# A change to a kernel

A Trainium2 kernel in Tile. Each change is traced through the code before it is run; then its result is given, and at the end why.

## The inputs

From the reference program:

~~~python
D_MODEL = 1024
BATCH = 1
SEQ = 512
DEPTH = 1
CHUNK = 64
CONV_WIDTH = D_MODEL
CONV_K = 31
LRU_WIDTH = D_MODEL
LRU_HEADS = 8
LRU_HEAD_DIM = LRU_WIDTH // LRU_HEADS
LRU_CONV_K = 4
LRU_C = 8.0
N_BRANCH = 2
N_EXPERTS = 32
TOP_K = 4
D_EXPERT = D_MODEL
SWIGLU_LIMIT = 7.0
SWIGLU_ALPHA = 1.702
MOE_BLOCK = 128
LN_EPS = 1e-5
DEEPNORM_ALPHA = (2.0 * DEPTH) ** 0.25
DEEPNORM_BETA = (8.0 * DEPTH) ** -0.25
IN_COLS = 2 * CONV_WIDTH + 2 * LRU_WIDTH + N_BRANCH * D_MODEL
kernel_name = 'hybrid_conv_rglru_moe_block'
_first_inputs = setup_inputs
~~~

The reference program's inputs, by name, type and shape:

~~~text
x: float32 [1, 512, 1024]
c: float32 [1, 1024]
w_ada: float32 [1, 1024, 6144]
b_ada: float32 [1, 6144]
w_in: float32 [1, 1024, 6144]
b_in: float32 [1, 6144]
w_cv_dw: float32 [1, 31, 1024]
b_cv_dw: float32 [1, 1024]
ln_cv_g: float32 [1, 1024]
ln_cv_b: float32 [1, 1024]
w_cv_out: float32 [1, 1024, 1024]
w_lru_conv: float32 [1, 4, 1024]
b_lru_conv: float32 [1, 1024]
w_lru_a: float32 [1, 8, 128, 128]
b_lru_a: float32 [1, 1024]
w_lru_x: float32 [1, 8, 128, 128]
b_lru_x: float32 [1, 1024]
lru_lambda: float32 [1, 1024]
w_lru_out: float32 [1, 1024, 1024]
w_o: float32 [1, 1024, 1024]
b_o: float32 [1, 1024]
ln1_g: float32 [1, 1024]
ln1_b: float32 [1, 1024]
w_router: float32 [1, 1024, 32]
b_router: float32 [1, 32]
w_up: float32 [1, 32, 1024, 2048]
b_up: float32 [1, 32, 2048]
w_down: float32 [1, 32, 1024, 1024]
b_down: float32 [1, 32, 1024]
ln2_g: float32 [1, 1024]
ln2_b: float32 [1, 1024]
~~~

## The kernel

This version passes the check below. Parts that the changes do not touch are left out, as marked.

~~~python
import math
from contextlib import ExitStack
import concourse.bass as bass
import concourse.tile as tile
from concourse import mybir
from concourse._compat import with_exitstack
FT = mybir.dt.float32
FR = mybir.dt.float32r
BF = mybir.dt.bfloat16
I32 = mybir.dt.int32
U32 = mybir.dt.uint32
AF = mybir.ActivationFunctionType
OP = mybir.AluOpType
ET = mybir.EngineType
D = 1024
S = 512
P = 128
NT = S // P
KD = D // P
E = 32
TOPK = 4
CK = 31
LK = 4
EPS = 1e-5
ALPHA = 2.0 ** 0.25
UNIT = 256
NU = 39
NC40 = 40
EC = 512
CUT = 2
DL = 18
R_RAW = 11
POOL_AT = 1536
SWIGLU_ALPHA = 1.702
GLU_MAX = 7.0 / (1.0 + math.exp(-7.0 * SWIGLU_ALPHA))
PC = {}
_n = 0
for _name, _cnt in (("b_ada", 48), ("b_in", 48), ("w_dw", 8 * CK), ("b_dw", 8), ("lncv_g", 8), ("lncv_b", 8),
                    ("w_lc", 8 * LK), ("b_lc", 8), ("b_la", 8), ("b_lx", 8), ("lam", 8)):
    PC[_name] = _n
    _n += _cnt
NPC = _n
ROWS = {"c": 0, "b_o": 1, "ln1_g": 2, "ln1_b": 3}
def bcast(ap, off, n, parts=P):
    return bass.AP(tensor=ap.tensor, offset=ap.offset + off, ap=[[0, parts], [1, n]])
def plan_steps():
    out = []
    for w in PLAN.split():
        w, _, n = w.partition("+")
        k = w.rstrip("0123456789")
        out.append((k, int(w[len(k):]), int(n or 0)))
# ... lines 52 to 55 left out
def tile_hybrid_block(ctx, tc, A, out, dbg=None):
    nc = tc.nc
    V, SC, G, PE, SP = nc.vector, nc.scalar, nc.gpsimd, nc.tensor, nc.sync
    dbg = dbg or {}
    const = ctx.enter_context(tc.tile_pool(name="const", bufs=1))
    dram = ctx.enter_context(tc.tile_pool(name="dram", bufs=1, space=bass.MemoryType.DRAM))
# ... lines 62 to 64 left out
    ident = const.tile([P, P], FT, name="ident")
# ... lines 66 to 69 left out
    R = {}
    main = ctx.enter_context(tc.tile_pool(name="main", bufs=1))
    mixer(ctx, tc, A, const, main, ident, eps, mod, u2_d, h_d, y_d, R, dbg)
    SP.dma_start(ln2, A["ln2"])
    experts(tc, A, ident, R, u2_d, h_d, y_d)
    final(tc, const, ident, eps, mod[:, 40:48], ln2[:, :8], ln2[:, 8:], R["raw"], y_d, out)
def mixer(ctx, tc, A, const, main, ident, eps, mod, u2_d, h_d, y_d, R, dbg):
    nc = tc.nc
    V, SC, G, PE, SP = nc.vector, nc.scalar, nc.gpsimd, nc.tensor, nc.sync
    st = ExitStack()
    cst = ExitStack()
    first = ctx.enter_context(tc.tile_pool(name="first", bufs=1))
    bm0 = first.tile([P, 1536], FT, name="bm0", tag="bm")
    gt0 = first.tile([P, NT, P], FT, name="gt0", tag="gt")
    xg = [first.tile([P, D], FT, name=f"xg{i}") for i in range(2)]
    cvp = cst.enter_context(tc.tile_pool(name="cvp", bufs=1))
# ... lines 86 to 89 left out
    jp = main.tile([P, 2048], I32, name="jp", tag="h8", bufs=10)[:, :P]
    G.iota(jp, pattern=[[1, P]], base=0, channel_multiplier=-1)
    V.tensor_scalar(ident, jp, 0.0, None, op0=OP.is_equal)
    def pcol(name, i, n=1):
        return pc[:, PC[name] + i:PC[name] + i + n]
    mmp = st.enter_context(tc.tile_pool(name="mmp", bufs=3, space=bass.MemoryType.PSUM))
    trp = st.enter_context(tc.tile_pool(name="trp", bufs=2, space=bass.MemoryType.PSUM))
    def h8(name, dt=FT):
        return main.tile([P, 2048], dt, name=name, tag="h8", bufs=10)
    half = [slice(0, 512), slice(512, D)]
    scratch = {"pr": [bm0[:, c] for c in half], "sg": [bm0[:, D:], gt0.rearrange("p t n -> p (t n)"),
                                                    cvp.tile([P, 512], FT, name="sg")],
               "t2": [xg[1][:, c] for c in half], "m": [x[:, c] for x in xg for c in half]}
    scratch["pr"] = [scratch[n][i] for i in range(2) for n in ("pr", "t2")]
    scratch["sq"] = [bm0[:, c] for c in half] + scratch["t2"] + scratch["sg"]
    turns = {}
    def t2(name, dt=FT):
        if name in ("yh", "yo", "gx"):
            return cvp.tile([P, 512], dt, name=name, tag="yo", bufs=4)
        tag = {"pr": "pr", "sg": "sg", "gb": "sg", "m": "m", "sq": "sq"}.get(name, "t2")
        turns[tag] = turns.get(tag, -1) + 1
        return scratch[tag][turns[tag] % len(scratch[tag])]
    def cvslot(name):
        return cvp.tile([P, CK - 1 + S], FT, name=name, tag="cv", bufs=10)
    first_banks = [0]
    def psum():
        first_banks[0] += 1
        if first_banks[0] in (4, 5):
            return mmp.tile([P, 512], FT, name="mm", tag="xa", bufs=2)
        return mmp.tile([P, 512], FT, name="mm")
    late = iter([("ada", i) for i in range(8, 24)])
    def lates(n):
        return [x for _, x in zip(range(n), late)]
    steps = plan_steps()
    of = {"li": 8, "lg": 12, "cg": 4, "cv": 0, "gb": 20, "ma": 16}
    seq = []
    for kind, i, n in steps:
        if kind in of:
            seq.append(("in", of[kind] + i))
        elif kind in ("lo", "co"):
            seq.append((kind, i))
        elif kind == "gates" and i == 0:
            seq.append(("lru", 0))
        seq += lates(n)
    early = seq[:2]
    lead = [early[int(x[1])] if x[0] == "w" else ("ada", int(x)) for x in "0 w0 4 1 5 w1 2 6 3 7".split()]
    seq = lead + seq[2:]
    seq += [("o", i) for i in range(4)]
    at = {x: i for i, x in enumerate(seq)}
    src = {"ada": lambda i: A["w_ada"][256 * i:256 * i + 256, :].rearrange("(a p) k -> p a k", p=P),
           "in": lambda i: A["w_in"][i], "lru": lambda i: A["w_lru"], "lo": lambda i: A["w_lru_out"][i],
           "co": lambda i: A["w_cv_out"][i], "o": lambda i: A["w_o"][i]}
    raws, splits = {}, {}
    lwh = main.tile([P, 2048], FR, name="lwh", tag="lw", bufs=2)
    lwl = main.tile([P, 2048], FR, name="lwl", tag="lw", bufs=2)
    loaded = [0]
    def load_to(n):
        while loaded[0] < min(n, len(seq)):
            kind, i = seq[loaded[0]]
            t = h8("raw") if (kind, i) in early else main.tile([P, 2048], FT, name="raw", tag="raw", bufs=3)
# ... lines 150 to 153 left out
    def split(kind, i, hi=None, lo=None):
        if (kind, i) in splits:
            return
        n = at[kind, i]
        load_to(n + 1)
        raw = raws.pop((kind, i))
        if kind == "lru":
            hi, lo = lwh, lwl
        hi = hi if hi is not None else main.tile([P, 2048], FR, name="whi", tag="whi", bufs=2)
        lo = lo if lo is not None else main.tile([P, 2048], FR, name="wlo", tag="wlo", bufs=2)
        SC.copy(hi, raw)
        c = EC if (kind, i) in early else 2048 if kind == "lo" or kind == "in" and (i < 8 or i >= 20) else POOL_AT
        V.tensor_sub(lo[:, :c], raw[:, :c], hi[:, :c])
        if c < 2048:
            G.tensor_sub(lo[:, c:], raw[:, c:], hi[:, c:])
        splits[kind, i] = (hi, lo)
        follow(n)
# ... lines 171 to 198 left out
        (wh, wl), (xh, xl) = w, x
        PE.matmul(ps, wh, xh, start=start, stop=False)
        PE.matmul(ps, wh, xl, start=False, stop=False)
        PE.matmul(ps, wl, xh, start=False, stop=stop)
    def cols(kind, i, j, mv):
        hi, lo = splits[kind, i]
        hi, lo = hi.rearrange("p (k n) -> p k n", k=KD), lo.rearrange("p (k n) -> p k n", k=KD)
        ps = psum()
# ... lines 207 to 215 left out
    xs = [h8(f"x{i}") for i in range(2)]
# ... lines 217 to 234 left out
        SC.activation(x, x, AF.Identity, bias=nb, scale=r)
# ... lines 236 to 243 left out
        SC.activation(u, pt, AF.Identity, bias=mod[:, k:k + 1], scale=mod[:, 8 + k:9 + k])
# ... lines 245 to 313 left out
    def lru_gates(g):
        wh, wl = lwh.rearrange("p (h n) -> p h n", h=8), lwl.rearrange("p (h n) -> p h n", h=8)
# ... lines 316 to 372 left out
    def conv_ops_pool(t):
# ... lines 374 to 378 left out
        def tap(k):
            pr = t2("pr")
            SC.activation(pr, ya[t][:, k:k + S], AF.Copy, scale=pcol("w_dw", t * CK + k))
            G.tensor_add(acc[t][:, :S], acc[t][:, :S], pr)
# ... lines 383 to 385 left out
    def cv_gate(c):
        ahead("in", 4 + c)
        for j in range(2):
            ps = cols("in", 4 + c, j, uT)
            sg[2 * c + j] = t2("sg")
            SC.activation(sg[2 * c + j], ps, AF.Sigmoid, bias=pcol("b_in", 8 + 2 * c + j))
    def cv_val(c):
        ahead("in", c)
        for j in range(2):
# ... lines 395 to 398 left out
            V.scalar_tensor_tensor(ya[t][:, CK - 1:], ps, pcol("b_in", t), sg[t], op0=OP.add, op1=OP.mult)
            if t not in pool_t:
                qd.append(conv_ops_dve(t))
            else:
                qp.append(conv_ops_pool(t))
    gb_tb = {}
    gbs = {}
    def gate_b(c):
        ahead("in", 20 + c)
        for j in range(2):
# ... lines 409 to 411 left out
            SC.activation(gbs[t], ps, AF.Sigmoid, bias=pcol("b_in", 40 + t))
    def lru_out(c):
        ahead("lo", c)
        for j in range(2):
# ... lines 416 to 418 left out
            ps = cols("lo", c, j, yl)
            V.tensor_mul(gb_tb[t // 4][:, (t % 4) * 512:(t % 4 + 1) * 512], ps, gbs[t])
    gam = {}
    def merge_a(c):
        ahead("in", 16 + c)
        for j in range(2):
# ... lines 425 to 428 left out
            SC.activation(gam[t // 4][:, (t % 4) * 512:(t % 4 + 1) * 512], ps, AF.Sigmoid, bias=pcol("b_in", 32 + t))
# ... lines 430 to 435 left out
    def gelu(g):
        with tc.issue_after(lrug[g]["i"].ins):
            SC.activation(lrug[g]["lg"], lrug[g]["lg"], AF.Gelu_apprx_tanh)
        ql.append(lru_rec(g))
    ln = {}
    def conv_norm(i):
        if i == 0:
# ... lines 443 to 445 left out
            parts = [acc[t][:, :S] for t in range(8)]
            for a, b in ((0, 2), (1, 3)):
                v = t2("sq")
                G.tensor_add(v, parts[a], parts[b])
                parts[a], parts[b] = v, None
            parts = [v for v in parts if v is not None]
            for i, v in enumerate(parts):
                PE.matmul(ln["s"], ones.to_broadcast([P, P]), v, start=i == 0, stop=i == len(parts) - 1)
            for t in range(8):
                V.scalar_tensor_tensor(acc[t][:, :S], ln["s"], -1.0 / D, acc[t][:, :S], op0=OP.mult, op1=OP.add)
        elif i == 1:
            ps = psum()
            for t in range(0, 8, 2):
# ... lines 459 to 462 left out
                PE.matmul(ps, ones.to_broadcast([P, P]), a, start=t == 0, stop=t == 6)
            rs = ln["r"] = t2("rs")
            SC.activation(rs, ps, AF.Sqrt, bias=eps, scale=1.0 / D)
            V.reciprocal(rs, rs)
        else:
            for t in range(8):
                V.tensor_mul(acc[t][:, :S], acc[t][:, :S], ln["r"])
                SC.activation(acc[t][:, :S], acc[t][:, :S], AF.Silu, bias=pcol("lncv_b", t), scale=pcol("lncv_g", t))
    ql = []
    do = {"li": lru_in, "lg": lru_gate, "gates": gates, "gelu": gelu, "cg": cv_gate, "cv": cv_val, "gb": gate_b, "lo": lru_out,
          "ma": merge_a, "ln": conv_norm}
    for kind, i, _ in steps:
# ... lines 475 to 480 left out
        if kind in of or kind == "lo":
# ... lines 482 to 485 left out
    for t in range(8):
        c = slice((t % 4) * 512, (t % 4 + 1) * 512)
        SC.copy(cvx[t // 4][0][:, c], acc[t][:, :S])
# ... lines 489 to 492 left out
    def cv_out(c):
        ahead("co", c)
        for j in range(2):
            t = 2 * c + j
            x = slice((t % 4) * 512, (t % 4 + 1) * 512)
# ... lines 498 to 501 left out
            SC.copy(mx[t // 4][0][:, x], m)
            V.tensor_sub(mx[t // 4][1][:, x], m, mx[t // 4][0][:, x])
            if "m" in dbg:
                SP.dma_start(dbg["m"][t * P:(t + 1) * P, :], m)
    zero = main.tile([P, 2048], FT, name="zero", tag="lw", bufs=2)[:, :D]
    G.memset(zero, 0.0)
    SP.dma_start(y_d.rearrange("(t p) d -> p t d", p=P), zero[:, None, :].to_broadcast([P, NT, D]))
    V.tensor_add(mod[:, 16:48], mod[:, 16:48], pcol("b_ada", 16, 32))
    V.tensor_scalar(mod[:, 32:40], mod[:, 32:40], 1.0, None, op0=OP.add)
    cst.close()
    hst = ExitStack()
    hp = hst.enter_context(tc.tile_pool(name="hp", bufs=1))
    rA, rB = (main.tile([P, 2048], FT, name=n, tag="lw", bufs=2) for n in ("rA", "rB"))
    g1, gb, l1g, l1b = rA[:, :D], rA[:, D:], rB[:, :D], rB[:, D:]
    def row_of(dst, j0):
        for a in range(2):
            pt = trp.tile([P, 512], FT, name="tr")
            for j in range(4):
                PE.transpose(pt[:, j * P:(j + 1) * P], mod[:, j0 + 4 * a + j:j0 + 4 * a + j + 1].to_broadcast([P, P]),
                             ident)
            SC.copy(dst[:, a * 512:(a + 1) * 512], pt)
    ts = [hp.tile([P, D], FT, name=f"t{T}") for T in range(NT)]
    wo = []
    def out_weights(i):
        load_to(at["o", i] + 1)
        v = raws["o", i].rearrange("p (k n) -> p k n", k=2)
        G.tensor_mul(v, v, g1[:, None, :].to_broadcast([P, 2, D]))
        split("o", i, *([h8("woh", FR), h8("wol", FR)] if i >= 2 else []))
        wo.append(splits["o", i])
    cv_out(0)
    row_of(g1, 16)
    SP.dma_start(gb, bcast(A["rows"], ROWS["b_o"] * D, D))
    G.tensor_mul(gb, gb, g1)
    cv_out(1)
    for T in range(NT):
        SP.dma_start(ts[T], A["x"][T * P:(T + 1) * P, :])
        SC.activation(ts[T], ts[T], AF.Copy, scale=ALPHA)
        G.tensor_add(ts[T], ts[T], gb)
    SP.dma_start(l1g, bcast(A["rows"], ROWS["ln1_g"] * D, D))
    SP.dma_start(l1b, bcast(A["rows"], ROWS["ln1_b"] * D, D))
# ... lines 542 to 545 left out
    R.update(router(tc, A, const, first, hp, ident, mod, psum, trp, dbg))
    rC = main.tile([P, 2048], FT, name="rC", tag="raw", bufs=3)
    sc2, sh2 = rC[:, :D], rC[:, D:]
    hTs = main.tile([P, 2048], FT, name="hTs", tag="raw", bufs=3)
    junk = main.tile([P, 2048], FT, name="junk", tag="raw", bufs=3)
    row_of(sc2, 32)
    row_of(sh2, 24)
    xacc = [mmp.tile([P, 512], FT, name=f"xa{i}", tag="xa", bufs=2) for i in range(2)]
    gt = first.tile([P, NT, P], FR, name="gt")
    def hproj(T):
        t, ma = ts[T], const.tile([P, 5], FT, name=f"ma{T}")
        ps = [psum() for _ in range(2)]
        for kk in range(4):
            for n in range(2):
                for k in (2 * kk, 2 * kk + 1):
                    c = slice(n * 512, (n + 1) * 512)
                    wh, wl = (w.rearrange("p (k n) -> p k n", k=2)[:, k % 2, c] for w in wo[kk])
                    mh, ml = (m.rearrange("p (k n) -> p k n", k=4)[:, k % 4, T * P:(T + 1) * P] for m in mx[k // 4])
                    PE.matmul(ps[n], mh, wh, start=k == 0, stop=False)
                    PE.matmul(ps[n], mh, wl, start=False, stop=False)
                    PE.matmul(ps[n], ml, wh, start=False, stop=k == KD - 1)
        for n in range(2):
            c = slice(n * 512, (n + 1) * 512)
            V.scalar_tensor_tensor(t[:, c], ps[n], 1.0, t[:, c], op0=OP.mult, op1=OP.add, accum_out=ma[:, (0, 4)[n]:(1, 5)[n]])
        V.tensor_scalar(ma[:, 1:2], ma[:, 0:1], ma[:, 4:5], -1.0 / D, op0=OP.add, op1=OP.mult)
        return ma
    def deviation(x, mv, junk):
        SC.activation(junk, x, AF.Square, bias=mv[:, 1:2], accum_out=mv[:, 2:3])
        SC.activation(mv[:, 3:4], mv[:, 2:3], AF.Sqrt, bias=eps, scale=1.0 / D)
    def hnorm(T, ma):
        t, h, mb = ts[T], xg[T % 2], const.tile([P, 4], FT, name=f"mb{T}")
        deviation(t, ma, junk[:, :D])
        V.scalar_tensor_tensor(h, t, ma[:, 1:2], l1g, op0=OP.add, op1=OP.mult)
        V.reciprocal(ma[:, 3:4], ma[:, 3:4])
        V.scalar_tensor_tensor(h, h, ma[:, 3:4], l1b, op0=OP.mult, op1=OP.add, accum_out=mb[:, 0:1])
# ... lines 581 to 584 left out
        for a in range(2):
            pt = trp.tile([P, 512], FT, name="tr")
            for j in range(4):
                k = 4 * a + j
                PE.transpose(pt[:, j * P:(j + 1) * P], h[:, k * P:(k + 1) * P], ident)
            SC.copy(hT[:, a * 512:(a + 1) * 512], pt)
        V.tensor_scalar(mb[:, 1:2], mb[:, 0:1], -1.0 / D, None, op0=OP.mult)
        deviation(h, mb, junk[:, D:])
        V.scalar_tensor_tensor(t, h, mb[:, 1:2], sc2, op0=OP.add, op1=OP.mult)
        V.reciprocal(mb[:, 3:4], mb[:, 3:4])
        V.scalar_tensor_tensor(t, t, mb[:, 3:4], sh2, op0=OP.mult, op1=OP.add)
# ... lines 596 to 598 left out
        R["topk"](T, hT, mb[:, 1:2], mb[:, 3:4])
        V.tensor_tensor(gt[:, T], R["slot1"][:, :P], R["pos0"][:, T].to_broadcast([P, P]), op=OP.is_equal)
        for k in range(KD):
            PE.matmul(xacc[k // 4][:, (k % 4) * P:(k % 4 + 1) * P], t[:, k * P:(k + 1) * P], gt[:, T].bitcast(FT),
                      start=T == 0 and k % 4 == 0, stop=T == NT - 1, skip_group_check=True)
    stage = h8("stage")[:, :1536]
    bm = first.tile([P, 1536], FR, name="bm")
    for a in range(4):
        SP.dma_start(stage[32 * a:32 * a + 32], A["b_moe"][:, 1536 * (a // 2):1536 * (a // 2 + 1)])
    for a, n in ((0, 3), (64, 1)):
        lin = stage[a:a + 64].rearrange("p (g n) -> p g n", g=3)[:, :n, 256:]
        G.tensor_scalar(lin, lin, 1.0, None, op0=OP.add)
    SC.copy(bm, stage)
    for a in (32, 96):
        G.tensor_sub(bm[a:a + 32], stage[a:a + 32], bm[a:a + 32])
    ix = [first.tile([P, 1], I32, name=f"ix{i}") for i in range(8)]
    wc = [first.tile([P, 2], FT, name=f"wc{i}") for i in range(8)]
    raw, wh, wl, xs = [], [], [], []
    R.update(bm=bm, gt=gt, xg=xg, ix=ix, wc=wc, raw=raw, wh=wh, wl=wl, xs=xs)
    def located(ps, ix, wc):
        V.tensor_scalar(ix, ps[:, 0:1], float(S), None, op0=OP.add)
        V.reduce_sum(wc[:, 0:1], ps[:, 1:3], axis=mybir.AxisListType.X)
        V.reduce_sum(wc[64:, 1:2], ps[:64, 1:3], axis=mybir.AxisListType.X)
    def rows_of_first():
        ax = R["list0"]
        R["late"]()
        ps = psum()
        for T in range(NT):
            PE.matmul(ps[:, 0:4], gt[:, T, :], ax[:, T, :], start=T == 0, stop=T == NT - 1)
        located(ps, ix[0], wc[0])
    def operands_of_first():
        for i in range(2):
            xs.append(main.tile([P, 2048], FR, name=f"xs{i}", tag="raw", bufs=3).rearrange("p (k n) -> p k n", k=KD))
        for x in xs[1:]:
            V.tensor_copy(x[:, 0, 0:1], ident[:, 0:1])
        for a in range(2):
# ... lines 635 to 640 stand in the diff
                w.append(main.tile([P, 2048], FR, name=f"part{i}", tag=tag, bufs=2).rearrange("p (k n) -> p k n", k=4))
        for n in range(2):
            h, l = (w[n].rearrange("p k n -> p (k n)") for w in (wh, wl))
            SC.copy(h, raw[n])
            G.tensor_sub(l, raw[n], h)
    def ahead_of(n, eng=SP):
        while len(raw) < n:
            raw.append(h8(f"ring{len(raw)}") if len(raw) < 10 else
                       main.tile([P, 2048], FT, name=f"ring{len(raw)}", tag="raw", bufs=3))
            eng.dma_start(raw[-1], piece(A, 0, len(raw) - 1))
    R["located"] = located
    ma = [hproj(0)]
    for T in range(NT):
        while len(ma) < min(T + 1 + 2, NT):
            ma.append(hproj(len(ma)))
        if T == 2:
            R["weights"](0, 2)
        if T == NT - 1:
            ahead_of(10)
        hnorm(T, ma[T])
    parts_of_first()
    operands_of_first()
    ahead_of(R_RAW)
    rows_of_first()
    R["plan"](R)
    hst.close()
    st.close()
def router(tc, A, keep, first, const, ident, mod, psum, trp, dbg):
    nc = tc.nc
    V, SC, G, PE, SP = nc.vector, nc.scalar, nc.gpsimd, nc.tensor, nc.sync
    R = {}
    wr = const.tile([P, KD, E], FT, name="wr")
# ... lines 673 to 680 left out
    V.tensor_scalar(tri_b, jp, 0.0, None, op0=OP.is_gt)
# ... lines 682 to 690 left out
    vid = const.tile([P, 1], FT, name="vid")
    V.tensor_scalar(vid, pf, 32.0, -32.0, op0=OP.is_ge, op1=OP.mult)
    V.tensor_add(vid, vid, pf)
    tok = const.tile([P, NT], FT, name="tok")
    for T in range(NT):
        V.tensor_scalar(tok[:, T:T + 1], pf, float(P * T - S), None, op0=OP.add)
# ... lines 697 to 703 stand in the diff
                         (selB, 64, 96, -32), (selB, 96, 128, -64)):
        V.tensor_scalar(sel[a:b], jp[a:b, :64], float(v), None, op0=OP.is_equal)
    C = const.tile([P, 3 * NC40], FT, name="C")
    V.memset(C, -1.0)
    for a, b, c in ((0, 64, 0), (64, 96, 1), (64, 96, 2), (96, 128, 2)):
        V.tensor_copy(C[a:b, c * NC40:(c + 1) * NC40], num[a:b])
    w64 = const.tile([P, 64], FT, name="w64")
    V.tensor_scalar(w64, slot1[:, :64], -1.0, 64.0, op0=OP.mult, op1=OP.add)
    V.memset(w64[:, 0:1], 64.0 * S)
    edge = const.tile([1, 5], FT, name="edge")
    for i, n in enumerate(EDGES):
# ... lines 715 to 717 left out
    wp = const.tile([P, KD, E], FT, name="wp")
    G.tensor_mul(wp, wr, mod[:, 32:40, None].to_broadcast([P, KD, E]))
    c1 = const.tile([P, E], FT, name="c1")
    ps = psum()
    for k in range(KD):
        PE.matmul(ps[:, :E], mod[:, 24 + k:25 + k].to_broadcast([P, P]), wr[:, k], start=k == 0, stop=k == KD - 1)
    for k in range(KD):
        PE.matmul(ps[:, E:2 * E], one.to_broadcast([P, P]), wp[:, k], start=k == 0, stop=k == KD - 1)
# ... lines 726 to 733 left out
    def topk(T, hT, nmu, r):
        ps = trp.tile([P, 2 * E], FT, name="lg", tag="lg", bufs=1)
        for k in range(KD):
            PE.matmul(ps[:, :E], hT[:, k * P:(k + 1) * P], wp[:, k], start=k == 0, stop=k == KD - 1)
        lg = const.tile([P, E], FT, name=f"lg{T}")
        ix = const.tile([P, 8], FT, name=f"ix{T}")
        iu = const.tile([P, 8], U32, name=f"iu{T}")
        V.scalar_tensor_tensor(lg, c1, nmu, ps[:, :E], op0=OP.mult, op1=OP.add)
        V.scalar_tensor_tensor(lg, lg, r, c0, op0=OP.mult, op1=OP.add)
# ... lines 743 to 746 left out
        V.tensor_copy(ix, iu)
        V.tensor_tensor(oh[:, T], num[:, None, :E].to_broadcast([P, TOPK, E]), ix[:, :TOPK, None].to_broadcast([P, TOPK, E]),
# ... lines 749 to 752 left out
        for U in range(T):
            PE.matmul(pp, ones_b, M[:, U, :], start=U == 0, stop=False)
        PE.matmul(pp, tri_b, M[:, T, :], start=T == 0, stop=True)
        qa = const.tile([P, E], FT, name=f"qa{T}")
        qb = const.tile([P, E], FT, name=f"qb{T}")
        V.scalar_tensor_tensor(qa, pp, float(UNIT), M[:, T, :], op0=OP.is_lt, op1=OP.mult)
        V.scalar_tensor_tensor(X[:, T, 0:32], pp, 1.0, qa, op0=OP.add, op1=OP.mult)
        V.tensor_copy(pos0[:, T], X[:, T, 0:1])
        V.tensor_sub(qb, M[:, T, :], qa)
        V.scalar_tensor_tensor(X[:, T, 32:64], pp, 1.0 - UNIT, qb, op0=OP.add, op1=OP.mult)
    def weights(a, b):
# ... lines 764 to 766 left out
        V.tensor_sub(w, m8[:, a:b, :TOPK], m8[:, a:b, 0:1].to_broadcast([P, n, TOPK]))
        SC.activation(w, w, AF.Exp)
        V.reduce_sum(sm, w, axis=mybir.AxisListType.X)
        V.reciprocal(sm, sm)
        V.tensor_mul(w, w, sm[:, :, None].to_broadcast([P, n, TOPK]))
        v, x = (o[:, a:b].rearrange("p t k e -> p (t k) e") for o in (oh, ow))
        V.tensor_mul(x, v, w.rearrange("p t k -> p (t k)")[:, :, None].to_broadcast([P, n * TOPK, E]))
        V.reduce_sum(X[:, a:b, 64:96], ow[:, a:b].rearrange("p t k e -> p t e k"), axis=mybir.AxisListType.X)
        px = trp.tile([P, 512], FT, name="tr")
        for T in range(a, b):
            PE.transpose(px[:96, T * P:(T + 1) * P], X[:, T, :], ident)
        SC.copy(XT[:, a * P:b * P], px[:96, a * P:b * P])
# ... lines 779 to 782 left out
    def late():
# ... lines 784 to 786 left out
    def plan(R):
        pt = psum()
        for T in range(NT):
            PE.matmul(pt[:, :E], ones_b, M[:, T, :], start=T == 0, stop=T == NT - 1)
# ... lines 791 to 794 left out
        V.scalar_tensor_tensor(key, cnt, 64.0, w64, op0=OP.mult, op1=OP.add)
# ... lines 796 to 798 left out
        for i, n in enumerate(EDGES):
            V.scalar_tensor_tensor(junk0, key[0:1], n * 64.0 + 63.5, one[0:1].to_broadcast([1, 64]), op0=OP.is_gt, op1=OP.mult,
                                   accum_out=nf[:, i:i + 1])
        V.tensor_tensor(nf[:, 5:], cnt[0:1, 0:1].to_broadcast([1, 5]), edge, op=OP.is_gt)
# ... lines 803 to 806 left out
        for i, sel, a in ((0, selA, 0), (1, selB, 64)):
            V.scalar_tensor_tensor(junk[a:], key[a:], 1.0, sel[a:], op0=OP.mult, op1=OP.mult, accum_out=kc[a:, i:i + 1])
            V.scalar_tensor_tensor(junk[a:], key[a:], kc[a:, i:i + 1], one[a:].to_broadcast([P - a, 64]), op0=OP.is_gt, op1=OP.mult,
# ... lines 810 to 814 left out
        for T in range(NT):
            PE.matmul(pS[:, T * 2 * NC40:(T + 1) * 2 * NC40], XT[:, T * P:(T + 1) * P], P2[:96, :2 * NC40],
                      start=T == 0, stop=True, skip_group_check=True)
# ... lines 818 to 823 left out
        PE.matmul(pe[0:1, :NC40], vid[0:64], P2[0:64, :NC40], start=True, stop=True)
        eid = keep.tile([1, NC40], I32, name="eid")
        V.tensor_copy(eid, pe[0:1, :NC40])
        SEL = keep.tile([P, 2, NC40], FR, name="SEL")
        for a in (0, 64):
            V.tensor_copy(SEL[a:a + 64, 0], P2[64:, 2 * NC40:])
            V.tensor_scalar(SEL[a:a + 64, 1], P2[64:, 2 * NC40:], 0.5, None, op0=OP.mult)
        R.update(eid=eid, ni=ni, SEL=SEL, pos1=pos1)
# ... lines 832 to 837 stand in the diff
ORDER = ORDER + list(range(TAIL, NU)) + list(range(FULL, 16))
def piece(A, e, h):
    g, a = group(h)
    w = A["w_up"][bass.ds(e, 1), g, a] if g < 4 else A["w_down"][bass.ds(e, 1), g - 4, a]
    return w.rearrange("o p n -> (o p) n")
def group(h):
    return (h // 2, h % 2) if h < 8 else (4 + h % 2, (h - 8) // 2)
def experts(tc, A, ident, R, u2_d, h_d, y_d):
    nc = tc.nc
    V, SC, G, PE, SP = nc.vector, nc.scalar, nc.gpsimd, nc.tensor, nc.sync
    st = ExitStack()
    st.enter_context(tc.manual_schedule())
    pool = st.enter_context(tc.tile_pool(name="moe", bufs=1, reuse_waits="tile"))
# ... lines 851 to 859 stand in the diff
    mmb = [pps.tile([P, 512], FT, name=f"mmb{i}") for i in range(4)]
    trb = [pps.tile([P, 512], FT, name=f"trb{i}") for i in range(4)]
    axb = trb[3]
    why = "counted on the chip from one-hot rows, so within the bounds"
    def counts(which, engines=None):
        kw = {"engines": engines} if engines else {}
        return [nc.values_load(R["ni"][0:1, i:i + 1], min_val=0, max_val=NU, skip_runtime_bounds_check_because=why, **kw)
                for i in which]
    n0, n192, n128, n64, f192, f128, f64 = counts((0, 1, 2, 3, 6, 7, 8))
    p192, p128, p64, p32, q32 = counts((1, 2, 3, 4, 9), (ET.Pool,))
    sp0, = counts((0,), (ET.SP,))
    ids = {}
    def expert_id(i):
        if i not in ids:
            r = ORDER[i]
            ids[i] = 0 if i == 0 else nc.values_load(R["eid"][0:1, r:r + 1], engines=(ET.SP,), min_val=0, max_val=E - 1,
                                                     skip_runtime_bounds_check_because=why)
        return ids[i]
    def load(n):
        i, h = divmod(n, 12)
        SP.dma_start(raw[n % R_RAW], piece(A, expert_id(i), h))
    def residual(j):
        SP.dma_start(raw[j].rearrange("p (t d) -> p t d", t=2), h_d.rearrange("(j t p) d -> j p t d", t=2, p=P)[j])
    def split(n, at=1536):
        r = raw[n % R_RAW]
        h, l = (w[n % NS].rearrange("p k n -> p (k n)") for w in (wh, wl))
        SC.copy(h, r)
        V.tensor_sub(l[:, :at], r[:, :at], h[:, :at])
        if at < 2048:
            G.tensor_sub(l[:, at:], r[:, at:], h[:, at:])
    def xi(i, b):
        return 2 if b else i % 2
    def ii(i, b):
        return 4 * b + i % 4
    def mark(i, b):
        r, c = ORDER[i], b + (i >= NU)
        V.tensor_tensor(gt, R["slot1"][:, None, c * P:(c + 1) * P].to_broadcast([P, NT, P]),
                        (R["pos1"][:, :, r:r + 1] if i else R["pos0"]).to_broadcast([P, NT, P]), op=OP.is_equal)
    def find(i, b):
        for T in range(NT):
            aux = R["aux"][:, T].rearrange("p r c -> p (r c)")[:, 3 * ORDER[i]:3 * ORDER[i] + 4]
            PE.matmul(axb[:, 0:4], gt[:, T, :], aux if i else R["list0"][:, T, :],
                      start=T == 0, stop=T == NT - 1)
    def found(i, b):
        j = ii(i, b)
        R["located"](axb, ix[j], wc[j])
    def fetch(i, b):
        j = ii(i, b)
        def gather(m):
            G.indirect_dma_start(out=xg[xi(i, b)][:m], out_offset=None, in_=u2_d[:, :],
                                 in_offset=bass.IndirectOffsetOnAxis(ap=ix[j][:m, 0:1], axis=0),
                                 bounds_check=S - 1, oob_is_err=False)
        r = ORDER[i]
        if i >= NU or i == 0:
            return gather(P)
# ... lines 915 to 921 stand in the diff
            return f(m)
        with tc.If(cond) as cmp:
            f(m)
        if kinds[1:]:
            with cmp.Else():
                rows(kinds[1:], f)
    def turn(i, b, a):
        for k in range(4):
            PE.transpose(trb[(2, 0)[b] + a][:, k * P:(k + 1) * P], xg[xi(i, b)][:, (4 * a + k) * P:(4 * a + k + 1) * P], ident)
# ... lines 931 to 961 stand in the diff
        V.tensor_scalar(sm[b][:, 1], v[:, 256:512], -6.0, 8.0, op0=OP.max, op1=OP.min)
    def gated(i, B, g, b):
        pr, li = sm[b][:, 0], sm[b][:, 1]
        V.tensor_mul(pr, bank(i, B, g, b)[:, 0:256], pr)
        V.scalar_tensor_tensor(li, pr, GLU_MAX, li, op0=OP.min, op1=OP.mult)
    def gate_turn(g, b):
        for k in range(2):
            PE.transpose(trb[b][:, k * P:(k + 1) * P], sm[b][:, 1, k * P:(k + 1) * P], ident)
    def gate_turned(g, b):
        v = trb[b][:, :2 * P].rearrange("p (k n) -> p k n", k=2)
        c = slice(2 * g, 2 * g + 2)
        SC.copy(hs[b][:, c, :P], v)
        V.tensor_sub(hs[b][:, c, P:], v, hs[b][:, c, :P])
    def fold(g, b):
        for k in range(4):
            PE.matmul(trb[1][:, (g % 2 * 4 + k) * 64:(g % 2 * 4 + k + 1) * 64], zb[:, k * P:(k + 1) * P], R["both"], start=True, stop=True)
    def fold_gate(g, b):
        pr, li = (sm[b][:, c, :P] for c in range(2))
        t = trb[1][:, g % 2 * 256:g % 2 * 256 + 256]
# ... lines 981 to 1001 stand in the diff
            V.scalar_tensor_tensor(y[:, c], ps[:m], w, y[:, c], op0=OP.mult, op1=OP.add)
        def scatter(m):
            G.indirect_dma_start(out=y_d[:, :], out_offset=bass.IndirectOffsetOnAxis(ap=ix[ii(i, b)][:m, 0:1], axis=0),
                                 in_=y[:m], in_offset=None, bounds_check=S - 1, oob_is_err=False, compute_op=OP.add)
        if g == 5:
            if m == 64 and b == 0:
# ... lines 1008 to 1014 stand in the diff
            return load(n)
        if i >= NU:
            return
        left = j < 2 and n % 12 < R_RAW
        if q < NU:
            with tc.If(sp0 > ORDER[q]) as cmp:
                load(n)
            if left:
                with cmp.Else():
                    kept(q, j)
        elif left:
            kept(q, j)
    def kept(q, j):
        if q - 1 < TAIL:
            residual(j)
        elif q - 1 < NU:
            with tc.If(sp0 > ORDER[q - 1]):
                residual(j)
# ... lines 1033 to 1045 stand in the diff
        for h in range(12):
            g = h // 2 - 1
            for b in part:
                if h in (2, 4, 6, 8, 11):
                    half(i, B, 4 if h == 11 else g, b)
            products(i, B, h)
            for b in whole:
                if h in (3, 5, 7, 9):
                    gate_turn(g, b)
# ... lines 1055 to 1065 stand in the diff
            for b in whole:
                if h in (2, 4, 6, 8):
                    gate(i, B, g, b)
                if h in (4, 6, 8):
                    gate_turned(g - 1, b)
            for b in part:
                if h in (3, 5, 7, 9):
                    fold_gate(g, b)
            if h == 11:
                for b in range(len(B)):
                    finish(i, B, 4, b)
            for b in range(nq):
# ... lines 1078 to 1101 stand in the diff
            if turns[b] == 10:
# ... lines 1103 to 1119 stand in the diff
        found(i, b)
        fetch(i, b)
        for a in range(2):
            turn(i, b, a)
            turned(i, b, a)
    def either(i, kinds):
        reg, B = kinds[0]
        if reg is None:
            return unit(i, B)
        with tc.If(reg > (ORDER[i] if i else 0)) as cmp:
            unit(i, B)
        with cmp.Else():
            either(i, kinds[1:])
    def either_of(i):
# ... lines 1134 to 1140 stand in the diff
            if i + 1 < NU:
                tail(i + 1)
    begin(0)
    for i in range(TAIL):
        either_of(i)
    tail(TAIL)
    with tc.If(n128 > FULL):
        for i in range(NU, len(ORDER)):
            with tc.If(n128 > ORDER[i]):
                expert_id(i)
# ... lines 1151 to 1155 left out
def final(tc, const, ident, eps, g2c, lgc, lbc, held, y_d, out):
    nc = tc.nc
    V, SC, G, PE, SP = nc.vector, nc.scalar, nc.gpsimd, nc.tensor, nc.sync
    st = ExitStack()
    pool = st.enter_context(tc.tile_pool(name="fin", bufs=1, reuse_waits="tile"))
    pps = st.enter_context(tc.tile_pool(name="finp", bufs=2, space=bass.MemoryType.PSUM, reuse_waits="tile"))
    g2, lg, lb = (pool.tile([P, D], FT, name=n) for n in ("g2", "lg", "lb"))
    hs = [held[T // 2][:, (T % 2) * D:(T % 2 + 1) * D] for T in range(NT)]
# ... lines 1164 to 1169 left out
    for row, col in ((g2, g2c), (lg, lgc), (lb, lbc)):
        for a in range(2):
            pt = pps.tile([P, 512], FT, name="tr")
            for j in range(4):
                PE.transpose(pt[:, j * P:(j + 1) * P], col[:, 4 * a + j:4 * a + j + 1].to_broadcast([P, P]), ident)
            SC.copy(row[:, a * 512:(a + 1) * 512], pt)
    mvs = [pool.tile([P, 4], FT, name=f"mv{T}") for T in range(NT)]
    def total(T):
        h, y, mv = hs[T], ys[T], mvs[T]
        G.tensor_mul(y, y, g2)
        V.scalar_tensor_tensor(h, h, ALPHA, y, op0=OP.mult, op1=OP.add, accum_out=mv[:, 0:1])
        V.tensor_scalar(mv[:, 1:2], mv[:, 0:1], -1.0 / D, None, op0=OP.mult)
        SC.activation(zs[T], h, AF.Square, bias=mv[:, 1:2], accum_out=mv[:, 2:3])
        SC.activation(mv[:, 3:4], mv[:, 2:3], AF.Sqrt, bias=eps, scale=1.0 / D)
        V.scalar_tensor_tensor(y, h, mv[:, 1:2], lg, op0=OP.add, op1=OP.mult)
    def norm(T):
        y, mv = ys[T], mvs[T]
        V.reciprocal(mv[:, 3:4], mv[:, 3:4])
        if T < NT - 1:
            SC.activation(y, y, AF.Copy, scale=mv[:, 3:4])
# ... lines 1190 to 1192 left out
        for c in (slice(0, 512), slice(512, D)):
            V.scalar_tensor_tensor(y[:, c], y[:, c], mv[:, 3:4], lb[:, c], op0=OP.mult, op1=OP.add)
# ... lines 1195 to 1201 left out
def softplus_neg8(nc, pool, out, lam):
    V, SC = nc.vector, nc.scalar
    n = out.shape[1]
    t = [pool.tile([P, n], FT, name=f"sp{i}") for i in range(6)]
    V.tensor_scalar(t[0], lam, -1.0, None, op0=OP.mult)
    V.tensor_max(t[1], t[0], lam)
    SC.activation(t[2], t[1], AF.Exp, scale=-1.0)
    V.tensor_scalar(t[3], t[2], 2.0, None, op0=OP.add)
# ... lines 1210 to 1218 left out
    V.tensor_scalar(t[0], t[0], 0.0, None, op0=OP.max)
    V.scalar_tensor_tensor(out, t[5], 2.0, t[0], op0=OP.mult, op1=OP.add)
    V.tensor_scalar(out, out, -8.0, None, op0=OP.mult)
def layout(inputs):
# ... lines 1223 to 1226 left out
    def pieces(w, n):
        k, m = w.shape
        return np.ascontiguousarray(w.reshape(KD, P, m // n, n).transpose(2, 1, 0, 3)).reshape(m // n, P, KD * n)
# ... lines 1230 to 1235 left out
    rows = np.stack([a["c"][0], a["b_o"][0], a["ln1_g"][0], a["ln1_b"][0]])
# ... lines 1237 to 1242 left out
    return {
        "x": c(a["x"][0]), "pcols": c(pcols), "rows": c(rows), "ln2": c(ln2), "w_ada": c(a["w_ada"][0].T),
        "w_in": pieces(a["w_in"][0], 256), "w_lru": c(lru), "w_lru_out": pieces(a["w_lru_out"][0], 256),
        "w_cv_out": pieces(a["w_cv_out"][0], 256), "w_o": c(o).reshape(4, P, 2048),
        "w_router": c(a["w_router"][0].reshape(KD, P, E).transpose(1, 0, 2)), "b_router": c(a["b_router"]),
# ... lines 1248 to 1264 left out
~~~

## The check

Each version is built for the chip and then run in the instruction-level simulator with its race detector on. The run must end, and the outputs must be finite and agree with the reference within bounds. A version can fail by a data race, a semaphore race, a deadlock, NaN or inf, wrong values, a read of memory that it has not written, or a refusal by the build. The simulator fills memory that was never written with NaN and refuses most reads of bytes that still belong to an earlier tile. Tile gives a tile its slot at its first write; tiles of one tag take their slots in the order in which the code first writes them, while other ready work may be reordered; a deadlock over slots is found when the kernel is built. The race detector takes semaphore waits and drains, with what follows from them, as order. Queue order serves between TensorE's matmuls and transposes, except in the row-tile case below; on another engine it does not order a compute instruction's write after an earlier compute instruction's read, whatever the distance. It also counts as data races, when nothing orders them, two engines on one PSUM bank and 32-partition quadrant, reads included; two matmuls from different row tiles of one tiling mode into one bank and quadrant; and two Pool instructions in which different Q7 cores both read or both write the same 16 partitions, the cores being counted from each operand's start partition. A wait on an engine's compute instruction covers its earlier compute instructions. Most reads of SBUF or PSUM bytes last written under another tensor's name are refused, padding included.

## Change 1, to the kernel above

~~~diff
--- before.py
+++ after.py
@@ -635,6 +635,7 @@
             x, c, v = xs[0], slice(4 * a, 4 * a + 4), xacc[a].rearrange("p (k n) -> p k n", k=4)
             SC.copy(x[:, c, 1::2], v)
             V.tensor_sub(x[:, c, 0::2], v, x[:, c, 1::2])
+            V.tensor_copy(xg[0][:, a * 256:a * 256 + 256].rearrange("p (k n) -> p k n", k=4), v[:, :, :64])
     def parts_of_first():
         for i, tags in enumerate((("whi", "wlo"), ("whi", "wlo"), ("lw", "lw"))):
             for w, tag in zip((wh, wl), tags):
@@ -697,7 +698,7 @@
     aux = keep.tile([P, NT, NC40, 3], FR, name="aux")
     V.tensor_copy(aux[:, :, :, 0], tok[:, :, None].to_broadcast([P, NT, NC40]))
     both = keep.tile([P, 64], FT, name="both")
-    V.tensor_add(both, ident[:, 0::2], ident[:, 1::2])
+    V.tensor_add(both, ident[:, :64], ident[:, 64:])
     selA = const.tile([P, 64], FT, name="selA")
     selB = const.tile([P, 64], FT, name="selB")
     for sel, a, b, v in ((selA, 0, 64, 0), (selA, 64, 96, -64), (selA, 96, 128, -96),
@@ -832,6 +833,7 @@
     R.update(list0=ax0, pos0=pos0, late=late, both=both, topk=topk, weights=weights, plan=plan, aux=aux, slot1=slot1)
     return R
 FULL = 8
+WHOLE = 32
 EDGES = (0, P + 64, P, 64, 32)
 ORDER = [0, FULL, FULL + 1] + [r for j in range(7) for r in (j + 1, *range(FULL + 2 + 3 * j, FULL + 5 + 3 * j))]
 TAIL = len(ORDER)
@@ -851,9 +853,10 @@
     pps = st.enter_context(tc.tile_pool(name="moep", bufs=1, space=bass.MemoryType.PSUM, reuse_waits="tile"))
     NS = 3
     raw, wh, wl, xs, xg, gt, ix, wc, bm = (R[n] for n in ("raw", "wh", "wl", "xs", "xg", "gt", "ix", "wc", "bm"))
+    hn, *xn = (pool.tile([P, KD, 64], FT, name=n) for n in ("hn", "xn0", "xn1"))
+    xn_first = xg[0][:, :KD * 64].rearrange("p (k n) -> p k n", k=KD)
     hs = [pool.tile([P, KD, 2 * P], FR, name=f"hs{i}") for i in range(2)]
     xg = xg + [pool.tile([P, D], FT, name="xg2")]
-    yt = [pool.tile([P, D], FT, name="yt"), xg[2]]
     G.memset(xg[2], 0.0)
     zb = pool.tile([P, 512], FT, name='zb')
     sm = [pool.tile([P, 2, 256], FT, name=f"sm{i}") for i in range(2)]
@@ -915,7 +918,7 @@
         if b:
             rows([(p192 > r, P), (p128 > r, 64)], gather)
         else:
-            rows([(p64 > r, P)] * (r < 32) + [(p32 > r, 64), (None, 32)], gather)
+            rows([(p64 > r, P)] * (r < WHOLE) + [(p32 > r, 64), (None, 32)], gather)
     def rows(kinds, f):
         cond, m = kinds[0]
         if cond is None:
@@ -931,31 +934,45 @@
     def turned(i, b, a):
         x, c = xs[b], slice(4 * a, 4 * a + 4)
         v = trb[(2, 0)[b] + a].rearrange("p (k n) -> p k n", k=4)
-        SC.copy(x[:, c, 1::2], v)
-        V.tensor_sub(x[:, c, 0::2], v, x[:, c, 1::2])
+        V.tensor_copy(xn[b][:, c, :], v[:, :, :64])
+        if ORDER[i] < WHOLE:
+            SC.copy(x[:, c, 1::2], v)
+            V.tensor_sub(x[:, c, 0::2], v, x[:, c, 1::2])
     bank0 = [0]
     for r in ORDER:
         bank0.append((bank0[-1] + 2 * (r >= FULL)) % 4)
     def bank(i, B, g, b):
         return mmb[(bank0[i] + 2 * g + b if len(B) == 2 else bank0[i] + g) % 4]
+    def bias(i, B, g, b, start, stop):
+        a, v = slice(g // 3 * 64, g // 3 * 64 + 64), 1 if B[b] < P else 0
+        PE.matmul(bank(i, B, g, b), R["SEL"][a, v, ORDER[i]:ORDER[i] + 1].to_broadcast([64, P]),
+                  bm[a, g % 3 * 512:(g % 3 + 1) * 512], start=start, stop=stop, skip_group_check=B[b] < P)
     def products(i, B, h):
         g, hf = group(h)
         n = 12 * i + h
-        w1, w2 = wh[n % NS], wl[n % NS]
         for b, m in enumerate(B):
             ps = bank(i, B, g, b)
+            if m < P:
+                x, r = (xn[b] if i or b else xn_first) if g < 4 else hn, raw[n % R_RAW].rearrange("p (k n) -> p k n", k=4)
+                if hf == 1 and g < 4:
+                    bias(i, B, g, b, False, False)
+                if h == 9:
+                    bias(i, B, 4, b, False, False)
+                    bias(i, B, 5, b, True, False)
+                for k in range(4):
+                    o = ps[64 * (k % 2):64 * (k % 2) + 64]
+                    PE.matmul(o, x[:, 4 * hf + k, :], r[:, k, :], start=hf == 0 and k < 2 and g < 5,
+                              stop=hf == 1 and k > 1, skip_group_check=True)
+                continue
+            w1, w2 = wh[n % NS], wl[n % NS]
             x = xs[b] if g < 4 else hs[b]
             hi, lo = (slice(1, None, 2), slice(0, None, 2)) if g < 4 else (slice(0, P), slice(P, None))
-            parts = [(w1, hi), (w1, lo), (w2, hi)] if m == P else [(w1, slice(0, P)), (w2, slice(0, P))]
-            steps = [(w, c, k) for p in (parts[:-1], parts[-1:]) for k in range(4) for w, c in p]
-            for n, (w, c, k) in enumerate(steps):
-                last = hf == 1 and n == len(steps) - 1
+            steps = [(w, c, k) for p in (((w1, hi), (w1, lo)), ((w2, hi),)) for k in range(4) for w, c in p]
+            for t, (w, c, k) in enumerate(steps):
+                last = hf == 1 and t == len(steps) - 1
                 if last:
-                    a = slice(g // 3 * 64, g // 3 * 64 + 64)
-                    n, v = (P, 1) if m < P and g < 4 else (m, 0)
-                    PE.matmul(ps[:n], R["SEL"][a, v, ORDER[i]:ORDER[i] + 1].to_broadcast([64, n]),
-                              bm[a, g % 3 * 512:(g % 3 + 1) * 512], start=False, stop=False)
-                PE.matmul(ps, x[:, 4 * hf + k, c], w[:, k, :], start=hf == 0 and n == 0, stop=last)
+                    bias(i, B, g, b, False, False)
+                PE.matmul(ps, x[:, 4 * hf + k, c], w[:, k, :], start=hf == 0 and t == 0, stop=last)
     def gate(i, B, g, b):
         v = bank(i, B, g, b)
         SC.activation(sm[b][:, 0], v[:, 0:256], AF.Sigmoid, scale=SWIGLU_ALPHA)
@@ -981,21 +998,17 @@
         SC.activation(pr, t[:, :P], AF.Sigmoid, scale=SWIGLU_ALPHA)
         V.tensor_scalar(li, t[:, P:], -6.0, 8.0, op0=OP.max, op1=OP.min)
         V.tensor_mul(pr, t[:, :P], pr)
-        V.scalar_tensor_tensor(li, pr, GLU_MAX, li, op0=OP.min, op1=OP.mult)
-        v = li.rearrange("p (k n) -> p k n", k=2)
-        c = slice(2 * g, 2 * g + 2)
-        V.tensor_copy(hs[b][:, c, 64:P], v)
-        V.tensor_sub(hs[b][:, c, 0:64], v, hs[b][:, c, 64:P])
+        V.scalar_tensor_tensor(hn[:, 2 * g:2 * g + 2, :].rearrange("p k n -> p (k n)"), pr, GLU_MAX, li, op0=OP.min, op1=OP.mult)
     def half(i, B, g, b):
         ps = bank(i, B, g, b)
         if g < 4:
             SC.copy(zb, ps)
         else:
-            SC.activation(yt[b][:64, (g % 2) * 512:(g % 2 + 1) * 512], ps[64:], AF.Copy,
+            SC.activation(xg[xi(i, b)][:64, (g % 2) * 512:(g % 2 + 1) * 512], ps[64:], AF.Copy,
                           scale=wc[ii(i, b)][64:, 1:2])
     def finish(i, B, g, b):
         m, c = B[b], slice((g - 4) * 512, (g - 3) * 512)
-        y, ps, w = yt[b][:m], bank(i, B, g, b), wc[ii(i, b)][:m, 0:1]
+        y, ps, w = xg[xi(i, b)][:m], bank(i, B, g, b), wc[ii(i, b)][:m, 0:1]
         if m == P:
             SC.activation(y[:, c], ps, AF.Copy, scale=w)
         else:
@@ -1008,7 +1021,7 @@
                 rows([(p32 > ORDER[i] if i else q32 > 0, 64), (None, 32)], scatter)
             else:
                 scatter(m)
-    MARK = 2
+    MARK = 0
     def refill(i, n):
         q, j = n // 12, n % R_RAW
         if q < TAIL or q == i:
@@ -1033,13 +1046,11 @@
     def unit(i, B):
         q = i + 1
         nq = blocks(q)
-        end = 12 * q if not nq else 12 * NU
+        end = 12 * q if not nq or ORDER[q] >= WHOLE else 12 * NU
         whole, part = [b for b, m in enumerate(B) if m == P], [b for b, m in enumerate(B) if m < P]
         turns = (9, 10 if whole else 9)
         if i == 0 and len(B) == 2:
             prepare(0, 1)
-        if i == 0:
-            mark(1, 0)
         at = [1344 if whole == [] else 1664] * 12
         if i and ORDER[i - 1] < FULL:
             at[0:2] = [2048, 2048]
@@ -1055,11 +1066,9 @@
             for b in part:
                 if h in (2, 4, 6, 8):
                     fold(g, b)
-            if i == h == 0:
-                find(1, 0)
-            for b in range(blocks(q + 1)):
-                if h == MARK + 2 + 3 * b:
-                    find(q + 1, b)
+            for b in range(nq):
+                if h == MARK + 1 + 2 * b:
+                    find(q, b)
             for b in range(nq):
                 if h - turns[b] in (0, 1):
                     turn(q, b, h - turns[b])
@@ -1078,24 +1087,20 @@
                 if h - 1 - turns[b] in (0, 1):
                     turned(q, b, h - 1 - turns[b])
             n = 12 * i + h + NS - 1
-            if n < end:
+            if whole and n < end:
                 split(n, at[h])
-            refill(i, n + R_RAW)
+            refill(i, 12 * i + h + R_RAW)
             for b in whole:
                 if h in (2, 4, 6, 8):
                     gated(i, B, g, b)
                 if h == 9:
                     gate_turned(3, b)
-            if i == h == 0:
-                found(1, 0)
-                fetch(1, 0)
-            for b in range(blocks(q + 1)):
-                if h == (5, 8)[b]:
-                    fetch(q + 1, b)
-                if h == MARK + 2 + 3 * b:
-                    found(q + 1, b)
-                if h == MARK + 3 * b:
-                    mark(q + 1, b)
+            for b in range(nq):
+                if h == MARK + 1 + 2 * b:
+                    found(q, b)
+                    fetch(q, b)
+                if h == MARK + 2 * b:
+                    mark(q, b)
         for b in part:
             half(i, B, 5, b)
         for b in range(nq):
@@ -1103,17 +1108,20 @@
                 turned(q, b, 1)
         for b in range(len(B)):
             finish(i, B, 5, b)
+        if not whole:
+            for n in range(12 * q, min(end, 12 * q + NS - 1)):
+                split(n)
     def blocks(i):
         return 0 if i >= NU else 2 if ORDER[i] < FULL else 1
     def begin(i):
-        for n in range(R_RAW, R_RAW + NS - 1) if not i else range(R_RAW):
+        for n in range(R_RAW) if i else ():
             load(12 * i + n)
         if i:
             for n in range(NS - 1):
                 split(12 * i + n)
-                if n + R_RAW < 12:
-                    load(12 * i + n + R_RAW)
             prepare(i, 0)
+        else:
+            expert_id(1)
     def prepare(i, b):
         mark(i, b)
         find(i, b)
@@ -1134,7 +1142,7 @@
         r = ORDER[i]
         expert_id(min(i + 2, NU - 1))
         a, b, c = (n192, n128, n64) if i else (f192, f128, f64)
-        either(i, [(a, (P, P)), (b, (P, 64))] * (r < FULL) + [(c, (P,))] * (r < 32) + [(None, (64,))])
+        either(i, [(a, (P, P)), (b, (P, 64))] * (r < FULL) + [(c, (P,))] * (r < WHOLE) + [(None, (64,))])
     def tail(i):
         with tc.If(n0 > ORDER[i]):
             either_of(i)
~~~

### Trace

1. Hunks in order.
- `operands_of_first`: a VectorE copy from PSUM `xacc[a]` into `xg[0]`, 256 columns per `a`.
- `router`: `both` now adds `ident[:, :64]` and `ident[:, 64:]`.
- New constant `WHOLE = 32`.
- `experts`: new tiles `hn`, `xn0`, `xn1`; view `xn_first` of `xg[0]`; `yt` removed.
- `fetch`, `either_of`: 32 becomes `WHOLE`.
- `turned`: writes `xn[b]`, and `xs` only below `WHOLE`.
- `products`: part blocks multiply fp32 `raw` into two 64-partition halves; `bias` is factored out.
- `fold_gate`: writes `hn`. `half`, `finish`: `xg[xi(i, b)]` replaces `yt`.
- `MARK = 0`; mark, find, found and fetch serve `q`, not `q + 1`.
- `split` only with `whole`; `refill` takes `12 * i + h + R_RAW`; part units split at the end; `begin` is shortened.

2. Is `xn_first` correct? `v` is `xacc[a]` seen as `[P, 4, 128]`, and slots 0 to 63 go to columns 256a to 256a+255, so K-tile 4a+k lies at (4a+k)*64. That is the `[P, 8, 64]` view. The bytes are written under `xg0`, the name they are read under. `hnorm(2)` used the tile earlier, and Tile tracks that. Next writers: unit 0's `half` or `finish` for g=4 at h=11, while `xn_first` is read at h=0..7; `fetch(1, 0)` goes to `xg[1]`. It holds.

3. Part products, numerically. For g=0, h=0: k=0 writes `ps[0:64]` and k=1 `ps[64:128]`, both with start. The Trainium skill's PSUM page makes `first_mm` clear the bank on the quadrants written, so k=0 clears quadrants 0-1 and k=1 clears 2-3; neither touches the other. k=2 and 3 add. At h=1 `bias` adds 128 rows of `SEL[.., 1]`, which is the half value, to already started quadrants. Folded, the two halves give one whole bias.
For g=4, start is at h=8, bias at h=9 without start, rest at h=10. For g=5, `bias(i, B, 5, b, True, False)` at h=9 starts all four quadrants, and `g < 5` keeps the products from clearing it. h=11 ends it. `finish` adds `ps[:m]*w` to the scaled `ps[64:]`, so again half plus half. Correct.

4. Does a bank get restarted too soon? With one block, g=4 reuses g=0's bank (read by `half` at h=2) and g=5 reuses g=1's (h=4). With two blocks g=4 reuses g=2's (read at h=6) and g=5 g=3's (read at h=8, while g=5 starts at h=9). Each reader is issued first, and Tile orders the bank.
Row tiles: the bias has K=64 starting at 0 or 64, the products K=128. Within one accumulation there is one bias only; a later one on the other rows follows an ACT or DVE read of the bank. No pair in the same mode is left open.

5. Operand legality: `x` is `[128, 64]` fp32, `r` is `[128, 512]` fp32, output one bank starting at partition 0 or 64, the column tile positions the skill's TensorE page allows. Both operands are `FT`; the bias has both in `FR`. The Trainium skill states no ban on fp32 with a column tile; this remains a small risk.

6. Is `hn` complete before use? `fold_gate` runs at h=3, 5, 7, 9 for g=0..3 and fills chunks 2g, 2g+1. h=8 and 9 read chunks 0-3 (written by h=5); h=10 and 11 read 4-7, the last written at h=9 after that trip's products. `fold` yields `[128 features, 64 tokens]` by adding token rows p and p+64, which matches the new `both`. Only one part block exists in any B, so one `hn` suffices.

7. `xn[b]`: `turned(q, b, a)` writes it in unit i after h=9, while unit i reads its own `xn` up to h=7. `prepare(0, 1)` writes `xn[1]` for unit 0. Every unit from 1 on has block 0 turned by its predecessor or by `begin`. No unwritten read arises.

8. `xg` as the result tile. Unit i writes `xg[i%2]`, whose embeddings were transposed in unit i-1. `fetch(q, 0)` at h=1 overwrites `xg[(i-1)%2]`, from which unit i-1 scatters; that gather waits by Tile's dependency.
`xg[2]`: can unit i use b=1 while q has two blocks? `ORDER` begins 0, 8, 9, 1, 10, 11, 12, 2; ranks below 8 are never adjacent, so no.
Stale rows: rows without a token have weight 0 and index S, so they become finite results that are not scattered. All three tiles were fully written at the start, so no NaN enters.

9. mark/find/found/fetch. Unit 0: h=0 `mark(1, 0)`; h=1 `find`, `found`, `fetch`; turn at h=9. With two blocks: `mark(q, 1)` h=2, find h=3, after the first find has read `gt`. `axb` is `trb[3]`, next used by `turn(q, 0, 1)` at h=10. Every block gets exactly one pass, and unit 0's own rows come from `located(ps, ix[0], wc[0])`.

10. Ring. Pieces 0..10 are loaded by `ahead_of(R_RAW)`, so `begin(0)` need load nothing. Unit 0 at h=0 loads piece 11 into slot 0 after `products(0)`; at h=11 piece 22 into slot 0, after `products(11)` read it. For q < NU, when unit q is to run, unit i ends with 12q..12q+10 present. Whole: split 12i+h+2 at h was loaded earlier. `expert_id(1)` precedes unit 0's load of piece 12, and `either_of(i)` obtains i+2 before it is needed.
For i>=NU, `begin` loads 11 pieces and h=0 adds the twelfth through `q == i`.

11. Split state. Unit i whole splits 12q, 12q+1 at h=10, 11; a part unit splits the same two afterwards into slots 0, 1 of `wh`. Rank 31 is unit 31, still below `WHOLE`, and unit 30 splits for it. Unit 31 has `ORDER[32] >= WHOLE`, so end=12q, and unit 32 is a part unit that needs none.
Residual: when q is absent, n=12q..12q+10 visits each slot once, hence slots 0 and 1 once, after their last reading product. The restoring after the extra units lies in lines left out.

12. Space: `hn`, `xn0`, `xn1` add 6 KiB and `yt` frees 4, net 2 KiB. The moe pool holds 6+16+4+2+4 = 32 KiB = 32768 bytes. The closed `cvp` pool held 10*2176 + 8192 + 2048 = 32000 bytes (slots padded to 32 bytes) beside the same outer pools, plus whatever lines 86 to 89 hold. The total cannot be formed, as const's lines are partly left out.

13. Queue cycles: SP loads wait on products, Pool gathers on earlier scatters, PE finds on VectorE marks issued the trip before. Every wait points to something earlier in code order.

14. Weighing: no fault was found in the printed lines. The riskiest new access is PE reading `raw` directly while `refill` reuses its slot, closed by `refill(i, 12 * i + h + R_RAW)` standing after `products(i, B, h)`. What stays open is space and fp32 column tiles. A pass is forecast.

Verdict before the run: it passes the check (chance of passing: 80 in 100).

### Result

The version passed the check. It also gave the right result on a Trainium2 chip.

## Why change 1 passed

A near version was refused by the build:

~~~text
ValueError: Not enough space for pool "hp" with 32.15625 kb per partition, max_allocated=0 in MemoryType.SB. There was 29.3125 kb per partition left
  Pool allocated at kernel.py:514
  line 1278, in kernel: tile_hybrid_block(tc, aps, out)
~~~

From that version to this one (the hunks that bear on the fault; 10 others are left out):

~~~diff
--- before.py
+++ after.py
@@ -510,5 +510,4 @@
     V.tensor_scalar(mod[:, 32:40], mod[:, 32:40], 1.0, None, op0=OP.add)
     cst.close()
-    late = ctx.enter_context(tc.tile_pool(name="late", bufs=1))
     hst = ExitStack()
     hp = hst.enter_context(tc.tile_pool(name="hp", bufs=1))
@@ -616,6 +615,5 @@
     wc = [first.tile([P, 2], FT, name=f"wc{i}") for i in range(8)]
     raw, wh, wl, xs = [], [], [], []
-    xn = [late.tile([P, KD, 64], FT, name=f"xn{i}") for i in range(2)]
-    R.update(bm=bm, gt=gt, xg=xg, ix=ix, wc=wc, raw=raw, wh=wh, wl=wl, xs=xs, xn=xn)
+    R.update(bm=bm, gt=gt, xg=xg, ix=ix, wc=wc, raw=raw, wh=wh, wl=wl, xs=xs)
     def located(ps, ix, wc):
         V.tensor_scalar(ix, ps[:, 0:1], float(S), None, op0=OP.add)
@@ -638,5 +636,5 @@
             SC.copy(x[:, c, 1::2], v)
             V.tensor_sub(x[:, c, 0::2], v, x[:, c, 1::2])
-            V.tensor_copy(xn[0][:, c, :], v[:, :, :64])
+            V.tensor_copy(xg[0][:, a * 256:a * 256 + 256].rearrange("p (k n) -> p k n", k=4), v[:, :, :64])
     def parts_of_first():
         for i, tags in enumerate((("whi", "wlo"), ("whi", "wlo"), ("lw", "lw"))):
@@ -855,10 +853,9 @@
     pps = st.enter_context(tc.tile_pool(name="moep", bufs=1, space=bass.MemoryType.PSUM, reuse_waits="tile"))
     NS = 3
-    raw, wh, wl, xs, xn, xg, gt, ix, wc, bm = (R[n] for n in ("raw", "wh", "wl", "xs", "xn", "xg", "gt", "ix", "wc", "bm"))
-    raw.append(pool.tile([P, 2048], FT, name="ring11"))
-    hn = pool.tile([P, KD, 64], FT, name="hn")
+    raw, wh, wl, xs, xg, gt, ix, wc, bm = (R[n] for n in ("raw", "wh", "wl", "xs", "xg", "gt", "ix", "wc", "bm"))
+    hn, *xn = (pool.tile([P, KD, 64], FT, name=n) for n in ("hn", "xn0", "xn1"))
+    xn_first = xg[0][:, :KD * 64].rearrange("p (k n) -> p k n", k=KD)
     hs = [pool.tile([P, KD, 2 * P], FR, name=f"hs{i}") for i in range(2)]
     xg = xg + [pool.tile([P, D], FT, name="xg2")]
-    yt = [pool.tile([P, D], FT, name="yt"), xg[2]]
     G.memset(xg[2], 0.0)
     zb = pool.tile([P, 512], FT, name='zb')
@@ -957,5 +954,5 @@
             ps = bank(i, B, g, b)
             if m < P:
-                x, r = xn[b] if g < 4 else hn, raw[n % R_RAW].rearrange("p (k n) -> p k n", k=4)
+                x, r = (xn[b] if i or b else xn_first) if g < 4 else hn, raw[n % R_RAW].rearrange("p (k n) -> p k n", k=4)
                 if hf == 1 and g < 4:
                     bias(i, B, g, b, False, False)
~~~

The place where it could most easily have broken is SBUF space while `hp` is open, because unit 0's fp32 operand is written in `operands_of_first`, before `hst.close()`. The message gives the deciding rule: a pool must fit in what the open pools leave per partition.

The near version opened `late` before `hp` and put both `xn` tiles in it: 2 × 8 × 64 × 4 = 4096 bytes. `hp` then needed 32.15625 kb with 29.3125 left, so it was short by 2.84375. Without `late` there are 33.3125, a margin of 1.15625.

This version takes `"hn", "xn0", "xn1"` from `moe`, which opens after `hst.close()` has given `hp` back. The operand needed before that is kept in existing bytes: `V.tensor_copy(xg[0][:, a * 256:a * 256 + 256]...` fills it, and `(xn[b] if i or b else xn_first)` reads it.

Dropping `yt` (4 KiB) for `xg[xi(i, b)]` and the separate `ring11` (8 KiB), with `xn0` and `xn1` (4 KiB) added, brings the printed `moe` tiles to 32 KiB. The near version's `moe` sums to 40 and likely would not have fitted either; that was not run.

The trace in hindsight. Step 2 decided most: it showed that `xn_first` lies in `xg[0]` in the right layout and that its next writer comes at h=11, after the reads at h=0..7.

Step 12 counts correctly (32 KiB for `moe`, 32000 bytes for `cvp` without lines 86 to 89), but it compares `moe` with `cvp` and leaves the total open. The tight pool in the message is `hp`, which the step does not weigh.

The pass settles space, and the fp32 column tiles of step 5 on the chip as well, since that run was right. Step 11 rests its last remark on left-out lines, and step 13 asserts its general order without tracing it.

To carry over. When a change adds tiles that must be written before a large pool closes, add their bytes to the pools open at that point; placing them in a later pool, with the first operand in a buffer already held, avoids the peak.
